# A change to a kernel

A Trainium2 kernel in raw Bass. Each change is traced through the code before it is run; then its result is given, and at the end why.

## The inputs

From the reference program:

~~~python
D_MODEL = 1024
BATCH = 1
SEQ = 256
DEPTH = 1
D_MIX = D_MODEL
HEAD_DIM = 64
D_ATTN = D_MIX // 2
D_CONV = D_MIX - D_ATTN
N_HEADS = D_ATTN // HEAD_DIM
N_KV = 2
HPG = N_HEADS // N_KV
KV_DIM = N_KV * HEAD_DIM
N_MIX_GROUPS = D_MIX // HEAD_DIM
CONV_WIDTH = 3
CMP_LEN = 32
CMP_STRIDE = 16
CMP_HIDDEN = 256
SLC_LEN = 64
N_SELECT = 16
WINDOW = 512
Q_BLOCK = 128
N_BUCKETS = 32
MAX_DISTANCE = 128
N_GROUPS = 8
EXPERTS_PER_GROUP = 8
N_EXPERTS = N_GROUPS * EXPERTS_PER_GROUP
TOP_K = 2
D_EXPERT = D_MODEL // 2
MOE_BLOCK = 128
FORCED_SCORE = 1e4
EPS = 1e-6
N_IN = D_ATTN + 6 * KV_DIM + 3 * N_HEADS + 3 * D_CONV
DEPTH_2 = 2
GRID_W = 64
CTX_LEN = 256
FOURIER_HEADS = 4
FOURIER_HEAD_DIM = D_MODEL // 8
FOURIER_WIDTH = FOURIER_HEADS * FOURIER_HEAD_DIM
N_Q_HEADS = (D_MODEL // 2) // HEAD_DIM
N_KV_HEADS = 2
GQA_GROUP = N_Q_HEADS // N_KV_HEADS
ATTN_WIDTH = N_Q_HEADS * HEAD_DIM
KV_WIDTH = N_KV_HEADS * HEAD_DIM
Q_END = FOURIER_WIDTH + ATTN_WIDTH
WINDOW_2 = 128
def setup_inputs(seed=0):
    out = dict(first_inputs(seed))
    for name, value in second_inputs(seed + 1).items():
        if name != "x":
            out[name + "_2"] = value
    return out
def setup_inputs(seed=0):
    import zlib
    import numpy as np
    out = dict(_drawn_inputs(seed))
    spreads = {}
    factors = {'b_ada': 3.81,
     'norm1_w': 5.698,
     'q_norm_w': 8.0,
     'k_norm_w': 8.0,
     'cmp_pos_k': 8.0,
     'cmp_pos_v': 3.447,
     'out_norm_w': 7.807,
     'norm2_w': 8.0,
     'b_group': 8.0,
     'b_expert': 8.0,
     'ctx_2': 3.863,
     'norm_mix_g_2': 10.471,
     'norm_ffn_g_2': 9.528,
     'attn_sink_2': 8.0,
     'ada_b_2': 2.675,
     'pool_scale_2': 5.573}
    for name, (base, spread) in spreads.items():
        noise = np.random.default_rng([zlib.crc32(name.encode()), seed]).standard_normal(out[name].shape)
        drawn = base * np.exp(spread * noise) if base else spread * noise
        out[name] = jnp.asarray(drawn.astype(out[name].dtype))
    for name, factor in factors.items():
        out[name] = (out[name] * factor).astype(out[name].dtype)
    return out
~~~

## The kernel

This version passes the check below. Parts that the changes do not touch are left out, as marked.

~~~python
import math
from contextlib import ExitStack
import numpy as np
import concourse.bass as bass
from concourse import mybir
F32 = mybir.dt.float32
F32R = mybir.dt.float32r
I32 = mybir.dt.int32
ACT = mybir.ActivationFunctionType
ALU = mybir.AluOpType
AX = mybir.AxisListType
P = 128
T = 256
NT = T // P
D = 1024
KD = D // P
HD = 64
NH = 8
NKV = 2
PAIRS = NH // NKV
EPS = 1e-6
NEG = -1.0e30
SCALE = HD ** -0.5
CMP_STRIDE, CMP_LEN = 16, 32
NC = (T - CMP_LEN) // CMP_STRIDE + 1
LPAIRS = CMP_LEN // 2
CMP_HID = 256
NB = 32
TABW = 448
C1, C0 = 384, 416
# ... lines 31 to 40 left out
NS = 6
CHUNK = 4096
# ... lines 43 to 58 left out
for _n, _w in [("cosn", 512), ("sinn", 512), ("cosd", 128), ("nsind", 128), ("pool", 2048), ("rcos", 64),
               ("rsin", 64), ("wmask", 512)]:
# ... lines 61 to 69 stand in the diff
RE = RK + 1
RM = RE + 3 * E
RL1 = RM + 6
RMO = RL1 + 12
# ... lines 74 to 77 left out
class Chain:
    def __init__(self, eng, sem):
        self.eng, self.sem, self.n, self.i = eng, sem, 0, None
# ... lines 81 to 85 left out
    def enter(self, i, per):
        self.before, self.n, self.i, self.per = self.n, 0, i, per
    def leave(self, times):
        assert self.n == self.per, (self.n, self.per)
        self.n, self.i = self.before + times * self.per, None
def build(nc, A, out):
    with ExitStack() as ctx:
# ... lines 93 to 100 left out
        sem = lambda n: ctx.enter_context(nc.semaphore(n))
# ... lines 102 to 108 left out
        modrow = sb("modrow", [P, 3 * 1536])
# ... lines 110 to 121 left out
        ps = ctx.enter_context(nc.psum_tensor("ps", [P, 8, 512], F32))
        epsc = small[:, 0:1]
# ... lines 124 to 127 left out
        SS = small[:, 24:48]
        RS = small[:, 48:72]
        nM = small[:, 72:84].rearrange("p (h b i) -> p h b i", h=2, b=3)
        SM = small[:, 84:96].rearrange("p (h b i) -> p h b i", h=2, b=3)
        CO = small[:, 96:108].rearrange("p (h b i) -> p h b i", h=2, b=3)
        sd24 = small[:, 112:136]
        G3 = small[:, 136:184].rearrange("p (h b i) -> p h b i", h=8, b=3)
        sd2 = small[:, 184:186]
        def C(n):
            return con[:, CON[n][0]:CON[n][1]]
        def V(n):
            return vec[:, VEC[n][0]:VEC[n][1]]
        ident, ones, tri = C("ident"), C("ones"), C("tri")
# ... lines 141 to 147 left out
        ksv = take(512).rearrange("p (t n) -> p t n", t=NT)
        kwg = take(560).rearrange("p (t n) -> p t n", t=NT)
        kTs, kTw = take(256), take(256)
        zone = take(3104)
        bT = zone[:, 0:1024].rearrange("p (f t) -> p f t", f=4)
        cT = zone[:, 1024:2048].rearrange("p (f t) -> p f t", f=4)
        vT = zone[:, 2048:2048 + 4 * 258].rearrange("p (f t) -> p f t", f=4)
        L = zone[:, 0:4 * TABW].rearrange("p (a n) -> p a n", a=4)
        PTs = zone[:, 1792:2816].rearrange("p (h n) -> p h n", h=2)
        hTf = hT[:, :, :].rearrange("p k t -> p (k t)")
        PTw = hTf[:, 0:768].rearrange("p (h n) -> p h n", h=2)
        qT = hTf[:, 768:1024]
        qn = hTf[:, 1024:1280].rearrange("p (t h d) -> p t h d", t=2, h=2)
        xnf = xn[:, :, :].rearrange("p t d -> p (t d)")
        sq = xnf[:, 0:1024]
        attn = xnf[:, 0:1024].rearrange("p (i h d) -> p i h d", i=2, h=NH)
        Ot = xnf[:, 1024:1792].rearrange("p (h b i d) -> p h b i d", h=2, b=3, i=2)
        kvT2 = xnf[:, 1024:2048].rearrange("p (v g t) -> p v g t", v=2, g=2)
        blk = take(2 * LPAIRS * 2 * NC).rearrange("p (v m g n) -> p v m g n", v=2, m=LPAIRS, g=2)
        hidS = xnf[:, 1024:1536]
        hidT = xnf[:, 1536:1664].rearrange("p (v n) -> p v n", v=4)
        kcn = xnf[:, 1664:1792]
        vc = take(256).rearrange("p (i g d) -> p i g d", i=2, g=2)
        kcT = take(16)
        tab = take(NH * TABW).rearrange("p (h n) -> p h n", h=NH)
# ... lines 173 to 230 left out
        loaded = [sem(f"ring_loaded{s}") for s in range(NS)]
        ring_used = sem("ring_used")
        con_in, x_in, bias_in, bias2_in, tab_in, misc_in, btab_out, out_done = map(
            sem, ["con_in", "x_in", "bias_in", "bias2_in", "tab_in", "misc_in", "btab_out", "out_done"])
        zeroed, cond_ready = sem("zeroed"), sem("cond_ready")
        chainD, chainD2, chainA = sem("chain_dve"), sem("chain_dve2"), sem("chain_act")
# ... lines 237 to 243 stand in the diff
                  "kc_ready"])
        tabr_mm, tabr_ev = sem("tabr_mm"), sem("tabr_ev")
        head_ss, head_sd, k_n, k_tr, k_ready = map(sem, ["head_ss", "head_sd", "k_n", "k_tr", "k_ready"])
        q_normed = sem("q_normed")
        a_qn, a_qtr, a_qT, a_s, a_w, a_M, a_E, a_T, a_P, a_O, a_done = map(
            sem, ["a_qn", "a_qtr", "a_qT", "a_s", "a_w", "a_M", "a_E", "a_T", "a_P", "a_O", "a_done"])
        at_n, at_tr, at_mix = map(sem, ["at_n", "at_tr", "at_mix"])
        g_mm, g_ev = sem("g_mm"), sem("g_ev")
# ... lines 252 to 270 left out
        first, later = Signals("first"), Signals("later")
        ov_loaded = [sem(f"ov_loaded{s}") for s in range(NS)]
        ov_used = sem("ov_used")
        first.loaded, first.used, first.before = loaded, ring_used, NS + RE
        later.loaded, later.used, later.before = ov_loaded, ov_used, NS
        def chunk_slot(n):
            return ring[:, n % NS, :]
        def done(eng, n, i=None):
            eng.wait_ge(ring_used, NS + n + 1 if i is None else i * NS + (NS + n + 1))
# ... lines 280 to 283 left out
        def _(sp):
            def load(n, src, w, i=None, per=NS):
                sp.wait_ge(ring_used, n + 1 if i is None else i * per + (n + 1))
                sp.dma_start(chunk_slot(n)[:, 0:w], src).then_inc(loaded[n % NS], 16)
            sp.dma_start(con[:, :], A["con"]).then_inc(con_in, 16)
            sp.dma_start(vec[:, :], A["vec"]).then_inc(con_in, 16)
            sp.dma_start(x[:, :, :], A["x"].rearrange("(t p) d -> p t d", p=P)).then_inc(x_in, 16)
            span = lambda w, a, b: (w[:, KD * a:KD * b], KD * (b - a))
            front = {n: (A["w_ada"][c], CHUNK) for c, n in enumerate(RA)}
            front.update({n: span(A["w_in"], IN_CUTS[c], IN_CUTS[c + 1]) for c, n in enumerate(RW)})
# ... lines 294 to 305 stand in the diff
            def quad_loads(i):
                for n in range(UNITS):
                    first.units(sp, i, n - NS + 1)
                    src = A[("w1", "w3", "w2")[n // 4]][bass.ds(i, 1), n % 4].rearrange("q p n -> p (q n)")
                    sp.dma_start(chunk_slot(RE + n), src).then_inc(loaded[(RE + n) % NS], 16)
# ... lines 311 to 322 left out
            sp.wait_ge(ov_ready, 1)
            nov = sp.value_load(ovi[0:1, 2 * OVR:2 * OVR + 1], min_val=0, max_val=NOV)
            with sp.If(nov > 0):
                sp.wait_ge(ring_used, NS + RE + 3 * E)
                with sp.Fori(0, OVR // QD) as i:
                    overflow_loads(i)
                sp.wait_ge(ov_used, NS + 3 * OVR)
# ... lines 330 to 336 stand in the diff
                g = NF * l + c
                s, v = g % 2, 16 * (g // 2 + 1)
                if g < 2:
                    sp.wait_ge(ring_used, NS + (RMO - 3, RMO + 1)[g])
                else:
                    sp.wait_ge(f_h, 2 * g - 2 if i is None else i * 4 + (2 * g - 2))
                part = lambda w: (w[l][c] if i is None else
                                  w[l][bass.ds(i * 2 + c, 1)].rearrange("c p n -> p (c n)"))
                sp.dma_start(w13[s], part(A["f13"])).then_inc(w13_in[s], 16)
# ... lines 346 to 371 left out
        def _(act):
# ... lines 373 to 393 left out
            def norm_out(u, b0):
                act.wait_ge(nrm_tr, u + 1)
                act.wait_ge(mod_ready, u + 1 + (u > 3))
                for k in range(KD // 2, KD):
                    last = nc.scalar.activation(hT[:, k, :], ps[:, b0 + k // 2, (k % 2) * T:(k % 2 + 1) * T], ACT.Identity,
                                                scale=Acol[:, k:k + 1], bias=Bcol[:, k:k + 1])
# ... lines 400 to 408 left out
            for h in range(NH):
                src = btab[h, 127:127 + P * 383].rearrange("(p w) -> p w", w=383)[:, 0:256]
                act.dma_start(tab[:, h, 0:256], src).then_inc(tab_in, 16)
            act.dma_start(cw2[:, 0, :, :].rearrange("p j n -> p (j n)"), A["cmp_k_w2"]).then_inc(misc_in, 16)
            act.dma_start(cw2[:, 1, :, :].rearrange("p j n -> p (j n)"), A["cmp_v_w2"]).then_inc(misc_in, 16)
            act.dma_start(wr.rearrange("p k n -> p (k n)"), A["wr"]).then_inc(misc_in, 16)
            act.dma_start(brB[:, :], A["br"].partition_broadcast(P)).then_inc(misc_in, 16)
            act.wait_ge(zeroed, 6)
# ... lines 417 to 480 stand in the diff
            act.wait_ge(at_mix, 1)
            act.dma_start(conb, A["conb"]).then_inc(block2_in, 16)
            act.dma_start(sinkB, A["sink"].partition_broadcast(P)).then_inc(block2_in, 16)
            act.wait_ge(context_in, 16)
            for t in range(NT):
                last = nc.scalar.activation(xnf[:, 1024:2048], ctx_in[:, t, :], ACT.Square, accum_out=cssc[:, t:t + 1])
                link(last)
            nc.scalar.activation(cexc, cssc, ACT.Sqrt, scale=1.0 / D, bias=epsc).then_inc(cx_sd, 1)
            act.wait_ge(cx_tr, 1)
            act.wait_ge(cx_mod, 1)
            for k in range(KD):
                last = nc.scalar.activation(ctxT[:, k, :], ps[:, k // 2, (k % 2) * T:(k % 2 + 1) * T], ACT.Identity,
                                            scale=AcolC[:, k:k + 1], bias=BcolC[:, k:k + 1])
# ... lines 494 to 536 left out
            def queries2(i, u):
                if u:
                    act.wait_ge(b_qtr, i * 2 + 1)
                one = bass.ds(i * 2 + u, 1)
# ... lines 541 to 593 left out
        def _(dve):
            link = Chain(dve, chainD)
            tt, ts, stt = nc.vector.tensor_tensor, nc.vector.tensor_scalar, nc.vector.scalar_tensor_tensor
# ... lines 597 to 609 left out
            def high_w(n, w):
                dve.wait_ge(ring_used, n + 2)
                dve.wait_ge(loaded[n % NS], 16 * (n // NS + 1))
                high(ringR[:, (n + 1) % NS, 0:KD * w], chunk_slot(n)[:, 0:KD * w]).then_inc(loaded[(n + 1) % NS], 16)
            def low_w(n, w):
                dve.wait_ge(loaded[(n + 1) % NS], 16 * ((n + 1) // NS + 1))
                low(ringR[:, n % NS, 0:KD * w], chunk_slot(n)[:, 0:KD * w], ringR[:, (n + 1) % NS, 0:KD * w]
                    ).then_inc(w_low, 1)
            def split_w(n, w):
                high_w(n, w)
                low_w(n, w)
# ... lines 621 to 639 left out
            def ada_round(r, bank):
                done(dve, RA[4 * r + 3])
                m = modrow[:, r * 512:(r + 1) * 512]
                tt(m, ps[:, bank, :], m, ALU.add).then_inc(ada_ev, 1)
            norm(0)
            dve.wait_ge(bias_in, 16)
            ada_round(0, 0)
            columns(0, 0, 4, 2, 1)
            dve.wait_ge(col_ev, 1)
# ... lines 649 to 659 stand in the diff
                for g in range(2):
# ... lines 661 to 663 left out
            last.then_inc(win_dve, 1)
            dve.wait_ge(win_dve, 1)
            for v in range(2):
                pos = V("posk" if v == 0 else "posv")
                for g in range(2):
                    for half in range(2):
                        src = kvT2[:, v, g, 16 * half:16 * half + 240].rearrange("p (n m) -> p m n", m=16)[:, 0:16:2, :]
# ... lines 671 to 703 stand in the diff
            link(last)
            for j in (1, 0):
                for f in range(4):
# ... lines 707 to 799 stand in the diff
            at3 = attn.rearrange("p j h d -> p (j h) d")
# ... lines 801 to 807 stand in the diff
            for j in range(4):
                last = ts(mixT[:, j, :], ps[:, 2 + j // 2, (j % 2) * T:(j % 2 + 1) * T], V("outn")[:, j:j + 1], None, ALU.mult)
            last.then_inc(at_mix, 1)
            nc.vector.memset(Ye, 0.0).then_inc(acc_zero, 1)
            stt(AcolC, ctxcol[:, 8:16], 1.0, V("nmix0"), ALU.add, ALU.mult)
# ... lines 813 to 1118 left out
        def _(pe):
            mm, tr = nc.tensor.matmul, nc.tensor.transpose
# ... lines 1121 to 1123 left out
            def ada_chunk(n, bank, s, cset, i=None):
                arrived(n, i)
                w = ring_view(n, KD)
                for k in range(KD):
                    for j in range(4):
                        last = mm(ps[32 * j:32 * j + 32, bank + s // 4, (s % 4) * P:(s % 4 + 1) * P], cond[:, cset, k, :],
                                  w[:, k, j * P:(j + 1) * P], start=(k == 0), stop=(k == KD - 1))
                last.then_inc(ring_used, 1)
# ... lines 1132 to 1166 left out
            def product(o, h, w, h_first, split):
                for n, (a, b) in enumerate(((0, 0), (1, 0), (0, 1))):
                    if split and n:
                        pe.wait_ge(*split[n - 1])
                    for k in range(KD):
                        ops = (h[a](k), w[b](k))
                        last = mm(o, *(ops if h_first else ops[::-1]), start=(n == 0 and k == 0),
                                  stop=(n == 2 and k == KD - 1))
# ... lines 1175 to 1181 stand in the diff
                for t in range(NT):
# ... lines 1183 to 1188 stand in the diff
                wH, wL = parts_of(n, w)
                for f in range(tiles):
                    c = slice(f * P, (f + 1) * P)
                    last = product(ps[:, b0 + f // 2, (f % 2) * T:(f % 2 + 1) * T],
                                   (lambda k: hh[:, k, :], lambda k: hl[:, k, :]),
# ... lines 1194 to 1259 stand in the diff
                        mm(ps[:, b0 + h, 0:256], qT[r, P:T], kT[r, :], start=True, stop=True)
                        last = mm(ps[:, b0 + h, 256:384], qT[r, 0:P], kT[r, 0:P], start=True, stop=True)
                        if b == 0:
# ... lines 1263 to 1270 stand in the diff
                            last = tr(ps[:, b0 + h, c * P:(c + 1) * P], L[:, 2 * b + h, c * P:(c + 1) * P], ident)
# ... lines 1272 to 1280 stand in the diff
                        mm(o(0, ii), PTs[0:47, h, 384:512], vc[0:47, ii, h, :], start=True, stop=True)
                    for b, (PT, kv) in enumerate(((PTs, ksv), (PTw, kwg))):
                        vv = [kv[:, t, P + h * HD:P + (h + 1) * HD] for t in range(NT)]
                        mm(o(1 + b, 0), PT[:, h, 0:P], vv[0], start=True, stop=False)
# ... lines 1285 to 1310 stand in the diff
            def project_out(n0, src, b0, ks, first, tiles=(0, 1), parts=(0, 1)):
# ... lines 1312 to 1645 left out
    kn = a["k_norm_w"][0]
# ... lines 1647 to 1679 left out
    A = {k: nc.dram_tensor(f"in_{k}", v.shape, F32, kind="ExternalInput").ap() for k, v in arrays.items()}
# ... lines 1681 to 1684 left out
~~~

## The check

Each version is built for the chip and then run in the instruction-level simulator with its race detector on. The run must end, and the outputs must be finite and agree with the reference within bounds. A version can fail by a data race, a semaphore race, a deadlock, NaN or inf, wrong values, a read of memory that it has not written, or a refusal by the build. The simulator fills memory that was never written with NaN and refuses most reads of bytes that still belong to an earlier tile.

## Change 1, to the kernel above

~~~diff
--- before.py
+++ after.py
@@ -61,9 +61,9 @@
     CONB[_n] = (_at, _at + _w)
     _at += _w
 NCONB = _at
-RA = (0, 1, 2, 3, 12, 13, 14, 15, 20, 21, 24, 25)
-RW = (4, 6, 8, 10, 16, 18)
-RC = 22
+RA = (0, 1, 2, 3, 6, 7, 10, 11, 16, 17, 20, 21)
+RW = (24, 4, 22, 8, 14, 18)
+RC = 12
 RL0 = 26
 RO = RL0 + 12
 RK = RO + 2
@@ -237,7 +237,7 @@
         ada_ev, col_tr, col_ev = map(sem, ["ada_ev", "col_tr", "col_ev"])
         nrm_sq, nrm_xn, nrm_tr, nrm_hT = map(sem, ["nrm_sq", "nrm_xn", "nrm_tr", "nrm_hT"])
         x_new, mod_ready = sem("x_new"), sem("mod_ready")
-        win_act, win_dve = map(sem, ["win_act", "win_dve"])
+        win_act, win_dve, q_first = map(sem, ["win_act", "win_dve", "q_first"])
         cv_sq, cv_sum, cv_sd, cv_y, cv_mix = map(sem, ["cv_sq", "cv_sum", "cv_sd", "cv_y", "cv_mix"])
         blk_ready, hid_act, hidT_tr, hidT_ev, kc_mm, kc_n, kc_tr, kc_ready = map(
             sem, ["blk_ready", "hid_act", "hidT_tr", "hidT_ev", "kc_mm", "kc_n", "kc_tr",
@@ -294,12 +294,8 @@
             front.update({RC: (A["cmp_k_w1"], CHUNK), RC + 1: (A["cmp_v_w1"], CHUNK)})
             for n in sorted(front):
                 load(n, *front[n])
-            def ada_loads(l, n):
-                with sp.Fori(0, 2) as i:
-                    for s in range(NS):
-                        one = A["ada_w_2"][bass.ds(i * NS + (l * 12 + s), 1)]
-                        load(n + s, one.rearrange("c p n -> p (c n)"), CHUNK, i)
-            ada_loads(0, RL0)
+            for c in range(12):
+                load(RL0 + c, A["ada_w_2"][c], CHUNK)
             for c in range(2):
                 load(RO + c, A["w_out"][c], CHUNK)
             load(RK, *span(A["mix_in"], MIX_CUTS[2], MIX_CUTS[3]))
@@ -330,7 +326,10 @@
             sp.end_ifs()
             for c in range(3):
                 load(RM + 2 * c, *span(A["mix_in"], MIX_CUTS[c], MIX_CUTS[c + 1]))
-            ada_loads(1, RL1)
+            with sp.Fori(0, 2) as i:
+                for c in range(NS):
+                    one = A["ada_w_2"][bass.ds(i * NS + (12 + c), 1)]
+                    load(RL1 + c, one.rearrange("c p n -> p (c n)"), CHUNK, i)
             for c in range(2):
                 load(RMO + c, A["mix_out"][c], CHUNK)
             def ffn_step(l, c, i=None):
@@ -417,64 +416,69 @@
             for l in range(1, 3):
                 act.dma_start(modrow[0:P:32, l * 1536:(l + 1) * 1536], A["adab"][l]).then_inc(bias2_in, 16)
             act.dma_start(modrow[1:P:32, 1536:3072], A["adab"][1]).then_inc(bias2_in, 16)
-            done(act, RW[0])
-            for t in range(NT):
-                last = nc.scalar.activation(q[:, t, :], ps[:, t, :], ACT.Copy)
-            last.then_inc(win_act, 1)
             done(act, RW[1])
             nc.scalar.activation(ksv, ps[:, 3, :].rearrange("p (t n) -> p t n", t=NT), ACT.Copy).then_inc(win_act, 1)
+            done(act, RW[3])
+            nc.scalar.activation(bT, ps[:, 0:2, :].rearrange("p b (f t) -> p (b f) t", f=2), ACT.Copy).then_inc(win_act, 1)
+            done(act, RC + 1)
+            nc.scalar.activation(hidS[0:30, :], ps[0:30, 7, :], ACT.Silu).then_inc(hid_act, 1)
+            done(act, RW[4])
+            nc.scalar.activation(cT, ps[:, 4:6, :].rearrange("p b (f t) -> p (b f) t", f=2), ACT.Copy).then_inc(win_act, 1)
+            act.wait_ge(head_ss, 1)
+            nc.scalar.activation(sd24[0:NC, 0:2], SS[0:NC, 0:2], ACT.Sqrt, scale=1.0 / HD,
+                                 bias=epsc[0:NC]).then_inc(head_sd, 1)
+            act.wait_ge(cv_y, 1)
+            nc.scalar.activation(sq.rearrange("p (f t) -> p f t", f=4), cT, ACT.Square).then_inc(cv_sq, 1)
             done(act, RW[2])
             for t in range(NT):
-                last = nc.scalar.activation(kwg[:, t, :], ps[:, 4 + t, 0:280], ACT.Copy)
-            link(last)
+                last = nc.scalar.activation(kwg[:, t, :], ps[:, 2 + t, 0:280], ACT.Copy)
+            last.then_inc(win_act, 1)
+            act.wait_ge(cv_sum, 1)
+            nc.scalar.activation(sq, ps[:, 0:2, :].rearrange("p b n -> p (b n)"), ACT.Sqrt, scale=1.0 / HD,
+                                 bias=epsc).then_inc(cv_sd, 1)
+            act.wait_ge(head_ss, 2)
+            nc.scalar.activation(sd24[:, 16:24], SS[:, 16:24], ACT.Sqrt, scale=1.0 / HD, bias=epsc).then_inc(head_sd, 1)
+            for t in range(NT):
+                if t == 0:
+                    act.wait_ge(q_first, 1)
+                else:
+                    done(act, RW[0])
+                nc.scalar.activation(q[:, t, :], ps[:, 4 + t, :], ACT.Copy).then_inc(win_act, 1)
+                act.wait_ge(head_ss, 3 + t)
+                nc.scalar.activation(sd24[:, 8 * t:8 * t + 8], SS[:, 8 * t:8 * t + 8], ACT.Sqrt, scale=1.0 / HD,
+                                     bias=epsc).then_inc(head_sd, 1)
+            q5 = q.rearrange("p t (h i d) -> p t h i d", h=2, d=HD)
+            def queries(u):
+                if u:
+                    act.wait_ge(a_qtr, u)
+                nc.scalar.activation(qn, q5[:, :, :, u:u + 1, :].rearrange("p t h i d -> p t h (i d)"), ACT.Copy
+                                     ).then_inc(a_qn, 1)
+            act.wait_ge(q_normed, 1)
+            queries(0)
+            act.wait_ge(win_act, 4)
             for t in range(NT):
                 last = nc.scalar.activation(
                     G3[:, :, :, 1 - t], kwg[:, t, 256:280].rearrange("p (h b) -> p h b", b=3), ACT.Sigmoid)
             last.then_inc(win_act, 1)
-            done(act, RW[3])
-            nc.scalar.activation(bT, ps[:, 6:8, :].rearrange("p b (f t) -> p (b f) t", f=2), ACT.Copy).then_inc(win_act, 1)
-            done(act, RW[4])
-            nc.scalar.activation(cT, ps[:, 0:2, :].rearrange("p b (f t) -> p (b f) t", f=2), ACT.Copy).then_inc(win_act, 1)
-            act.wait_ge(head_ss, 1)
-            nc.scalar.activation(sd24, SS, ACT.Sqrt, scale=1.0 / HD, bias=epsc).then_inc(head_sd, 1)
-            act.wait_ge(cv_y, 1)
-            nc.scalar.activation(sq.rearrange("p (f t) -> p f t", f=4), cT, ACT.Square).then_inc(cv_sq, 1)
-            act.wait_ge(cv_sum, 1)
-            nc.scalar.activation(sq, ps[:, 0:2, :].rearrange("p b n -> p (b n)"), ACT.Sqrt, scale=1.0 / HD,
-                                 bias=epsc).then_inc(cv_sd, 1)
-            done(act, RC + 1)
-            nc.scalar.activation(hidS[0:30, :], ps[0:30, 4, :], ACT.Silu).then_inc(hid_act, 1)
-            act.wait_ge(head_ss, 2)
-            nc.scalar.activation(sd24[0:NC, 0:2], SS[0:NC, 0:2], ACT.Sqrt, scale=1.0 / HD,
-                                 bias=epsc[0:NC]).then_inc(head_sd, 1)
-            q5 = q.rearrange("p t (h i d) -> p t h i d", h=2, d=HD)
-            def queries(i, u):
-                if u:
-                    act.wait_ge(a_qtr, i * 2 + 1)
-                one = bass.ds(i * 2 + u, 1)
-                nc.scalar.activation(qn, q5[:, :, :, one, :].rearrange("p t h i d -> p t h (i d)"), ACT.Copy
-                                     ).then_inc(a_qn, 1)
-            act.wait_ge(q_normed, 1)
-            with act.Fori(0, PAIRS // 2) as i:
-                queries(i, 0)
-                queries(i, 1)
-                for u in range(2):
-                    act.wait_ge(a_M, i * 2 + (u + 1))
-                    for a in range(4):
-                        h, b = a % 2, 1 + a // 2
-                        for ii, (lo, hi) in enumerate([(0, 256), (256, 384)]):
-                            nc.scalar.activation(L[:, a, lo:hi], L[:, a, lo:hi], ACT.Exp, bias=nM[:, h, b, ii:ii + 1],
-                                                 accum_out=SM[:, h, b, ii:ii + 1])
-                    for h in range(2):
-                        for ii, lo in enumerate([C1, C0]):
-                            last = nc.scalar.activation(L[:, h, lo:lo + NC], L[:, h, lo:lo + NC], ACT.Exp,
-                                                        bias=nM[:, h, 0, ii:ii + 1], accum_out=SM[:, h, 0, ii:ii + 1])
-                    last.then_inc(a_E, 1)
-                    act.wait_ge(a_T, i * 4 + (2 * u + 2))
-                    nc.scalar.activation(PTw, ps[:, 4:6, 0:384], ACT.Copy).then_inc(a_P, 1)
+            for u in range(PAIRS):
+                if u + 1 < PAIRS:
+                    queries(u + 1)
+                act.wait_ge(a_M, u + 1)
+                for a in range(4):
+                    h, b = a % 2, 1 + a // 2
+                    for ii, (lo, hi) in enumerate([(0, 256), (256, 384)]):
+                        nc.scalar.activation(L[:, a, lo:hi], L[:, a, lo:hi], ACT.Exp, bias=nM[:, h, b, ii:ii + 1],
+                                             accum_out=SM[:, h, b, ii:ii + 1])
+                for h in range(2):
+                    for ii, lo in enumerate([C1, C0]):
+                        last = nc.scalar.activation(L[:, h, lo:lo + NC], L[:, h, lo:lo + NC], ACT.Exp,
+                                                    bias=nM[:, h, 0, ii:ii + 1], accum_out=SM[:, h, 0, ii:ii + 1])
+                last.then_inc(a_E, 1)
+                act.wait_ge(a_T, 2 * u + 2)
+                nc.scalar.activation(PTw, ps[:, 4:6, 0:384], ACT.Copy).then_inc(a_P, 1)
             act.wait_ge(a_done, PAIRS)
             act.dma_start(ctx_in, A["ctx"].rearrange("(t p) d -> p t d", p=P)).then_inc(context_in, 16)
-            act.wait_ge(head_ss, 3)
+            act.wait_ge(head_ss, 5)
             nc.scalar.activation(sd24[:, 0:16], SS[:, 0:16], ACT.Sqrt, scale=1.0 / HD, bias=epsc).then_inc(head_sd, 1)
             act.wait_ge(g_mm, 1)
             nc.scalar.activation(gB[:, :], ps[:, 0:2, :].rearrange("p b n -> p (b n)"), ACT.Copy).then_inc(g_ev, 1)
@@ -649,11 +653,9 @@
             modulation(modcol[:, 0, :], V("norm1"))
             norm_out(0, 4)
             high_h(1, 2)
-            high_w(RW[0], 512)
+            high_w(RW[1], 512)
             low_h(1)
-            low_w(RW[0], 512)
-            split_w(RW[1], 512)
-            split_w(RW[2], 280)
+            low_w(RW[1], 512)
             split_w(RW[3], 512)
             done(dve, RW[1])
             for v in range(2):
@@ -671,33 +673,48 @@
                         last = tt(blk[:, v, 8 * half:8 * half + 8, g, :], src,
                                   pos[:, 8 * half:8 * half + 8].unsqueeze(2).to_broadcast([P, 8, NC]), ALU.add)
             last.then_inc(blk_ready, 1)
+            def head_squares(n, kk):
+                k4 = kk[:, :, 0:P]
+                s4 = xnf[:, 1792:2048]
+                link(tt(s4.rearrange("p (t n) -> p t n", t=NT), k4, k4, ALU.mult))
+                link(nc.vector.tensor_reduce(SS[:, 16 + 4 * n:20 + 4 * n], s4.rearrange("p (h d) -> p h d", d=HD), AX.X,
+                                             ALU.add))
+            dve.wait_ge(win_act, 1)
+            dve.wait_ge(blk_ready, 1)
+            head_squares(0, ksv)
+            split_w(RW[4], 512)
+            ada_round(1, 6)
+            dve.wait_ge(tab_in, 32 + 16 * NH)
+            link(tt(tab[:, :, 0:256], tab[:, :, 0:256], C("cmask").unsqueeze(1).to_broadcast([P, NH, 256]), ALU.add))
+            nc.vector.tensor_copy(tab[:, :, 256:384], tab[:, :, 128:256])
+            nc.vector.memset(tab[:, :, C0 + 7:C0 + NC], NEG)
+            nc.vector.tensor_copy(tab[:, :, C0:C0 + 7], tab[:, :, 159:256:16])
+            link(nc.vector.tensor_copy(tab[:, :, C1:C1 + NC], tab[:, :, 31:256:16]))
+            split_w(RW[5], 512)
+            dve.wait_ge(hidT_tr, 1)
+            nc.vector.tensor_copy(hidT[:, :, 0:30], ps[:, 7, 384:512].rearrange("p (v n) -> p v n", v=4)[:, :, 0:30]
+                                  ).then_inc(hidT_ev, 1)
+            dve.wait_ge(kc_mm, 1)
+            kc = ps[0:NC, 7, 0:128]
+            dve.wait_ge(zeroed, 5)
+            nc.vector.tensor_copy(vc[0:NC, 0, :, :], ps[0:NC, 7, 128:256].rearrange("p (g d) -> p g d", g=2))
+            nc.vector.tensor_copy(vc[32:32 + NC, 1, :, :], ps[32:32 + NC, 7, 128:256].rearrange("p (g d) -> p g d", g=2))
+            link(nc.vector.tensor_copy(kcn[0:NC, :], kc))
+            link(tt(hidS[0:NC, 0:128], kcn[0:NC, :], kcn[0:NC, :], ALU.mult))
+            nc.vector.tensor_reduce(SS[0:NC, 0:2], hidS[0:NC, 0:128].rearrange("p (g d) -> p g d", g=2), AX.X,
+                                    ALU.add).then_inc(head_ss, 1)
+            dve.wait_ge(head_sd, 1)
+            link(nc.vector.reciprocal(sd24[0:NC, 2:4], sd24[0:NC, 0:2]))
+            tt(kcn[0:NC, :].rearrange("p (g d) -> p g d", g=2), kcn[0:NC, :].rearrange("p (g d) -> p g d", g=2),
+               sd24[0:NC, 2:4].unsqueeze(2).to_broadcast([NC, 2, HD]), ALU.mult).then_inc(kc_n, 1)
+            split_w(RW[2], 280)
+            kn = V("kn")
+            dve.wait_ge(kc_tr, 1)
+            ts(kcT[:, 0:NC], ps[:, 7, 256:256 + NC], kn[:, 0:1], None, ALU.mult).then_inc(kc_ready, 1)
+            done(dve, RW[5])
             dve.wait_ge(win_act, 3)
-            qh = q.rearrange("p t (h d) -> p (t h) d", d=HD)
-            sq3 = sq.rearrange("p (h d) -> p h d", d=HD)
-            link(tt(sq3, qh, qh, ALU.mult))
-            link(nc.vector.tensor_reduce(SS[:, 0:16], sq3, AX.X, ALU.add))
-            for n, kk in enumerate((ksv, kwg)):
-                k4 = kk[:, :, 0:P]
-                s4 = sq[:, 0:256].rearrange("p (t n) -> p t n", t=2)
-                link(tt(s4, k4, k4, ALU.mult))
-                link(nc.vector.tensor_reduce(SS[:, 16 + 4 * n:20 + 4 * n], sq3[:, 0:4, :], AX.X, ALU.add))
-            dve.sem_inc(head_ss, 1)
-            split_w(RW[4], 512)
-            ada_round(1, 4)
-            split_w(RW[5], 512)
-            dve.wait_ge(head_sd, 1)
-            link(nc.vector.reciprocal(RS, sd24))
-            for n, kk in enumerate((ksv, kwg)):
-                for t in range(NT):
-                    k3 = kk[:, t, 0:P].rearrange("p (g d) -> p g d", g=2)
-                    r = RS[:, 16 + 4 * n + 2 * t:18 + 4 * n + 2 * t].unsqueeze(2).to_broadcast([P, 2, HD])
-                    last = tt(k3, k3, r, ALU.mult)
-            last.then_inc(k_n, 1)
-            tt(qh, qh, RS[:, 0:16].unsqueeze(2).to_broadcast([P, 16, HD]), ALU.mult).then_inc(q_normed, 1)
-            done(dve, RW[5])
-            dve.wait_ge(win_act, 5)
             dve.wait_ge(zeroed, 3)
-            link(tt(vT[:, :, 2:258], ps[:, 2:4, :].rearrange("p b (f t) -> p (b f) t", f=2), cT, ALU.mult))
+            link(tt(vT[:, :, 2:258], ps[:, 0:2, :].rearrange("p b (f t) -> p (b f) t", f=2), cT, ALU.mult))
             cw = V("conv").rearrange("p (j f) -> p j f", j=3)
             for f in range(4):
                 last = ts(cT[:, f, :], vT[:, f, 2:258], cw[:, 2, f:f + 1], None, ALU.mult)
@@ -707,93 +724,99 @@
                     last = stt(cT[:, f, :], vT[:, f, j:j + T], cw[:, j, f:f + 1], cT[:, f, :], ALU.mult, ALU.add)
                 link(last)
             tt(cT, cT, bT, ALU.mult).then_inc(cv_y, 1)
-            dve.wait_ge(k_tr, 1)
-            kn = V("kn")
-            ts(kTs, ps[:, 7, 0:256], kn[:, 1:2], None, ALU.mult)
-            ts(kTw, ps[:, 7, 256:512], kn[:, 2:3], None, ALU.mult).then_inc(k_ready, 1)
+            split_w(RW[0], 512)
+            ada_round(2, 6)
+            dve.wait_ge(win_act, 4)
+            head_squares(1, kwg)
+            dve.sem_inc(head_ss, 1)
+            dve.wait_ge(head_sd, 2)
+            link(nc.vector.reciprocal(RS[:, 16:24], sd24[:, 16:24]))
+            for n, kk in enumerate((ksv, kwg)):
+                for t in range(NT):
+                    k3 = kk[:, t, 0:P].rearrange("p (g d) -> p g d", g=2)
+                    r = RS[:, 16 + 4 * n + 2 * t:18 + 4 * n + 2 * t].unsqueeze(2).to_broadcast([P, 2, HD])
+                    last = tt(k3, k3, r, ALU.mult)
+            last.then_inc(k_n, 1)
             dve.wait_ge(cv_sd, 1)
             link(nc.vector.reciprocal(sq, sq))
+            qs = xnf[:, 1024:1536].rearrange("p (h d) -> p h d", d=HD)
+            for t in range(NT):
+                qt = q[:, t, :].rearrange("p (h d) -> p h d", d=HD)
+                h8 = slice(8 * t, 8 * t + 8)
+                dve.wait_ge(win_act, 5 + t)
+                link(tt(qs, qt, qt, ALU.mult))
+                nc.vector.tensor_reduce(SS[:, h8], qs, AX.X, ALU.add).then_inc(head_ss, 1)
+                dve.wait_ge(head_sd, 3 + t)
+                link(nc.vector.reciprocal(RS[:, h8], sd24[:, h8]))
+                last = tt(qt, qt, RS[:, h8].unsqueeze(2).to_broadcast([P, 8, HD]), ALU.mult)
+            last.then_inc(q_normed, 1)
+            dve.wait_ge(k_tr, 1)
+            ts(kTs, ps[:, 2, 0:256], kn[:, 1:2], None, ALU.mult)
+            ts(kTw, ps[:, 2, 256:512], kn[:, 2:3], None, ALU.mult).then_inc(k_ready, 1)
+            done(dve, RW[0])
             for f in range(4):
                 last = stt(mixT[:, 4 + f, :], cT[:, f, :], V("outn")[:, 4 + f:5 + f], sq[:, f * T:(f + 1) * T], ALU.mult,
                            ALU.mult)
             last.then_inc(cv_mix, 1)
-            dve.wait_ge(hidT_tr, 1)
-            nc.vector.tensor_copy(hidT[:, :, 0:30], ps[:, 6, 384:512].rearrange("p (v n) -> p v n", v=4)[:, :, 0:30]
-                                  ).then_inc(hidT_ev, 1)
-            dve.wait_ge(kc_mm, 1)
-            kc = ps[0:NC, 6, 0:128]
-            dve.wait_ge(zeroed, 5)
-            nc.vector.tensor_copy(vc[0:NC, 0, :, :], ps[0:NC, 6, 128:256].rearrange("p (g d) -> p g d", g=2))
-            nc.vector.tensor_copy(vc[32:32 + NC, 1, :, :], ps[32:32 + NC, 6, 128:256].rearrange("p (g d) -> p g d", g=2))
-            link(nc.vector.tensor_copy(kcn[0:NC, :], kc))
-            link(tt(hidS[0:NC, 0:128], kcn[0:NC, :], kcn[0:NC, :], ALU.mult))
-            nc.vector.tensor_reduce(SS[0:NC, 0:2], hidS[0:NC, 0:128].rearrange("p (g d) -> p g d", g=2), AX.X,
-                                    ALU.add).then_inc(head_ss, 1)
-            dve.wait_ge(head_sd, 2)
-            link(nc.vector.reciprocal(sd24[0:NC, 2:4], sd24[0:NC, 0:2]))
-            tt(kcn[0:NC, :].rearrange("p (g d) -> p g d", g=2), kcn[0:NC, :].rearrange("p (g d) -> p g d", g=2),
-               sd24[0:NC, 2:4].unsqueeze(2).to_broadcast([NC, 2, HD]), ALU.mult).then_inc(kc_n, 1)
-            ada_round(2, 5)
-            dve.wait_ge(kc_tr, 1)
-            ts(kcT[:, 0:NC], ps[:, 6, 256:256 + NC], kn[:, 0:1], None, ALU.mult).then_inc(kc_ready, 1)
-            dve.wait_ge(tab_in, 32 + 16 * NH)
-            link(tt(tab[:, :, 0:256], tab[:, :, 0:256], C("cmask").unsqueeze(1).to_broadcast([P, NH, 256]), ALU.add))
-            nc.vector.tensor_copy(tab[:, :, 256:384], tab[:, :, 128:256])
-            nc.vector.memset(tab[:, :, C0 + 7:C0 + NC], NEG)
-            nc.vector.tensor_copy(tab[:, :, C0:C0 + 7], tab[:, :, 159:256:16])
-            nc.vector.memset(L[:, 0:2, C1 + NC:C0], 0.0)
-            link(nc.vector.tensor_copy(tab[:, :, C1:C1 + NC], tab[:, :, 31:256:16]))
+            dve.wait_ge(cv_mix, 1)
+            link(nc.vector.memset(L[:, 0:2, C1 + NC:C0], 0.0))
             tab4 = tab.rearrange("p (h i) n -> p h i n", h=2)
             G4 = G3.rearrange("p (h i) b j -> p h i (b j)", h=2)
             attn5 = attn.rearrange("p j (h i) d -> p h j i d", h=2)
             COf = CO.rearrange("p h b j -> p h (b j)")
             split = lambda ap: ap.rearrange("p h (j n) -> p h j n", j=2)[:, :, :, 0:NC]
-            def logits(i, u):
-                dve.wait_ge(a_qtr, i * 2 + (u + 1))
+            def logits(u):
+                dve.wait_ge(a_qtr, u + 1)
                 ts(qT, ps[:, 1, 256:512], V("qn"), SCALE, ALU.mult, ALU.mult).then_inc(a_qT, 1)
-                tb = tab4[:, :, bass.ds(i * 2 + u, 1), :].rearrange("p h i n -> p h (i n)")
-                dve.wait_ge(a_s, i * 2 + (u + 1))
+                tb = tab4[:, :, u, :]
+                dve.wait_ge(a_s, u + 1)
                 tt(L[:, 0:2, 0:384], ps[:, 2:4, 0:384], tb[:, :, 0:384], ALU.add)
                 tt(split(L[:, 0:2, C1:TABW]), split(ps[:, 2:4, C1:TABW]), split(tb[:, :, C1:TABW]), ALU.add)
-                dve.wait_ge(a_w, i * 2 + (u + 1))
+                dve.wait_ge(a_w, u + 1)
                 link(tt(L[:, 2:4, 0:384], ps[:, 4:6, 0:384], tb[:, :, 0:384], ALU.add))
                 Lb = L.rearrange("p (b h) n -> p h b n", b=2)
                 nc.vector.tensor_reduce(nM[:, :, 1:3, 0], Lb[:, :, :, 0:256], AX.X, ALU.max, negate=True)
                 nc.vector.tensor_reduce(nM[:, :, 1:3, 1], Lb[:, :, :, 256:384], AX.X, ALU.max, negate=True)
                 link(nc.vector.tensor_reduce(nM[:, :, 0, :], split(L[:, 0:2, C1:TABW]), AX.X, ALU.max, negate=True))
                 ts(nM[:, :, 0, :], nM[:, :, 0, :], -0.01 * NEG, None, ALU.min).then_inc(a_M, 1)
-            def probabilities(i, u):
-                dve.wait_ge(a_E, i * 2 + (u + 1))
+            def probabilities(u):
+                dve.wait_ge(a_E, u + 1)
                 link(ts(CO, SM, 1e-30, None, ALU.max))
                 link(nc.vector.reciprocal(CO, CO))
-                g = G4[:, :, bass.ds(i * 2 + u, 1), :].rearrange("p h i n -> p h (i n)")
-                link(tt(COf, COf, g, ALU.mult))
-                dve.wait_ge(a_T, i * 4 + (2 * u + 1))
+                dve.wait_ge(win_act, 7)
+                link(tt(COf, COf, G4[:, :, u, :], ALU.mult))
+                dve.wait_ge(a_T, 2 * u + 1)
                 nc.vector.tensor_copy(PTs[:, :, 0:384], ps[:, 2:4, 0:384])
                 nc.vector.tensor_copy(PTs[0:47, :, 384:512], ps[0:47, 2:4, 384:512]).then_inc(a_P, 1)
-            def combined(i, u):
-                dve.wait_ge(a_O, i * 2 + (u + 1))
+            def combined(u):
+                dve.wait_ge(a_O, u + 1)
                 link(tt(Ot.rearrange("p h b j d -> p h (b j) d"), ps[:, 6:8, 0:384].rearrange("p h (c d) -> p h c d", d=HD),
                         COf.unsqueeze(3).to_broadcast([P, 2, 6, HD]), ALU.mult))
                 link(tt(Ot[:, :, 0], Ot[:, :, 0], Ot[:, :, 1], ALU.add))
-                one = bass.ds(i * 2 + u, 1)
-                tt(attn5[:, :, :, one, :].rearrange("p h j i d -> p h j (i d)"), Ot[:, :, 0], Ot[:, :, 2], ALU.add
-                   ).then_inc(a_done, 1)
+                tt(attn5[:, :, :, u, :], Ot[:, :, 0], Ot[:, :, 2], ALU.add).then_inc(a_done, 1)
+            def ada_half(n):
+                done(dve, RL0 + NS * n + NS - 1)
+                m = modrow[:, 1536 + n * 768:1536 + (n + 1) * 768]
+                tt(m, ps[:, 0:2, :].rearrange("p b n -> p (b n)")[:, 0:768], m, ALU.add).then_inc(ada_ev, 1)
             def ada_sums(l, n, i, bank):
                 done(dve, n + NS - 1, i)
                 m = modrow[:, bass.ds(i * 768 + l * 1536, 768)]
                 tt(m, ps[:, bank:bank + 2, :].rearrange("p b n -> p (b n)")[:, 0:768], m, ALU.add).then_inc(ada_ev, 1)
             dve.wait_ge(bias2_in, 48)
-            with dve.Fori(0, PAIRS // 2) as i:
-                link.enter(i, 14)
-                logits(i, 0)
-                probabilities(i, 0)
-                logits(i, 1)
-                combined(i, 0)
-                probabilities(i, 1)
-                ada_sums(1, RL0, i, 0)
-                combined(i, 1)
-            link.leave(PAIRS // 2)
+            logits(0)
+            probabilities(0)
+            logits(1)
+            combined(0)
+            ada_half(0)
+            probabilities(1)
+            logits(2)
+            combined(1)
+            probabilities(2)
+            logits(3)
+            combined(2)
+            probabilities(3)
+            ada_half(1)
+            combined(3)
             columns(0, 4, 8, 0, 2)
             columns(1, 0, 8, 2, 3)
             dve.wait_ge(a_done, PAIRS)
@@ -801,7 +824,7 @@
             sqa = zone[:, 0:1024].rearrange("p (h d) -> p h d", d=HD)
             link(tt(sqa, at3, at3, ALU.mult))
             nc.vector.tensor_reduce(SS[:, 0:16], sqa, AX.X, ALU.add).then_inc(head_ss, 1)
-            dve.wait_ge(head_sd, 3)
+            dve.wait_ge(head_sd, 5)
             link(nc.vector.reciprocal(RS[:, 0:16], sd24[:, 0:16]))
             tt(at3, at3, RS[:, 0:16].unsqueeze(2).to_broadcast([P, 16, HD]), ALU.mult).then_inc(at_n, 1)
             dve.wait_ge(at_tr, 1)
@@ -1175,7 +1198,7 @@
                 return last
             def low_parts(use, part):
                 return ((h_split, 2 * use), (w_low, part))
-            def tokens(n, w, cols, banks, split):
+            def tokens(n, w, cols, banks, split, first=None):
                 arrived(n + 1)
                 wH, wL = parts_of(n, w)
                 c = slice(cols, cols + banks[0].shape[1])
@@ -1183,6 +1206,8 @@
                     q = slice(t * P, (t + 1) * P)
                     last = product(banks[t], (lambda k: hh[:, k, q], lambda k: hl[:, k, q]),
                                    (lambda k: wH[:, k, c], lambda k: wL[:, k, c]), True, split if t == 0 else None)
+                    if first is not None and t == 0:
+                        last.then_inc(first, 1)
                 return last
             def features(n, w, tiles, b0, split):
                 arrived(n + 1)
@@ -1194,66 +1219,71 @@
                                    (lambda k: wH[:, k, c], lambda k: wL[:, k, c]), False, split if f == 0 else None)
                 return last
             pe.wait_ge(h_split, 1)
-            tokens(RW[0], 512, 0, [ps[:, t, :] for t in range(NT)], low_parts(1, 1)).then_inc(ring_used, 2)
-            features(RW[1], 512, 2, 2, low_parts(1, 2))
+            features(RW[1], 512, 2, 2, low_parts(1, 1))
             tokens(RW[1], 512, 256, [ps[:, 3, t * 256:(t + 1) * 256] for t in range(NT)], None).then_inc(ring_used, 2)
-            tokens(RW[2], 280, 0, [ps[:, 4 + t, 0:280] for t in range(NT)], low_parts(1, 3)).then_inc(ring_used, 2)
-            features(RW[3], 512, 4, 6, low_parts(1, 4)).then_inc(ring_used, 2)
-            pe.wait_ge(win_act, 3)
-            for c in range(4):
-                ada_chunk(RA[4 + c], 4, c, 0)
-            features(RW[4], 512, 4, 0, low_parts(1, 5)).then_inc(ring_used, 2)
-            pe.wait_ge(win_dve, 1)
-            features(RW[5], 512, 4, 2, low_parts(1, 6)).then_inc(ring_used, 2)
-            ada_chunk(RA[8], 5, 0, 0)
-            pe.wait_ge(k_n, 1)
-            pe.wait_ge(win_act, 4)
-            for n, kk in enumerate((ksv, kwg)):
-                for t in range(NT):
-                    last = tr(ps[:, 7, n * T + t * P:n * T + (t + 1) * P], kk[:, t, 0:P], ident)
-            last.then_inc(k_tr, 1)
-            ada_chunk(RA[9], 5, 1, 0)
-            pe.wait_ge(cv_sq, 1)
-            for f in range(4):
-                last = mm(ps[:, f // 2, (f % 2) * T:(f % 2 + 1) * T], C("bd"), sq[:, f * T:(f + 1) * T], start=True,
-                          stop=True)
-            last.then_inc(cv_sum, 1)
+            ada_chunk(RA[4], 6, 0, 0)
+            ada_chunk(RA[5], 6, 1, 0)
+            features(RW[3], 512, 4, 0, low_parts(1, 2)).then_inc(ring_used, 2)
+            ada_chunk(RA[6], 6, 2, 0)
+            ada_chunk(RA[7], 6, 3, 0)
             pe.wait_ge(blk_ready, 1)
-            pe.wait_ge(ada_ev, 2)
             for v in range(2):
                 arrived(RC + v)
                 w = ring_view(RC + v, LPAIRS)
                 for m in range(LPAIRS):
-                    last = mm(ps[0:30, 4, v * CMP_HID:(v + 1) * CMP_HID], blk[:, v, m, :, :].rearrange("p g n -> p (g n)"),
+                    last = mm(ps[0:30, 7, v * CMP_HID:(v + 1) * CMP_HID], blk[:, v, m, :, :].rearrange("p g n -> p (g n)"),
                               w[:, m, :], start=(m == 0), stop=(m == LPAIRS - 1))
                 last.then_inc(ring_used, 1)
-            ada_chunk(RA[10], 5, 2, 0)
+            features(RW[4], 512, 4, 4, low_parts(1, 3)).then_inc(ring_used, 2)
             pe.wait_ge(hid_act, 1)
             for v in range(4):
-                last = tr(ps[:, 6, 384 + v * 32:384 + v * 32 + 30], hidS[0:30, v * P:(v + 1) * P], ident[0:30, 0:30])
+                last = tr(ps[:, 7, 384 + v * 32:384 + v * 32 + 30], hidS[0:30, v * P:(v + 1) * P], ident[0:30, 0:30])
             last.then_inc(hidT_tr, 1)
+            pe.wait_ge(ada_ev, 2)
+            ada_chunk(RA[8], 6, 0, 0)
+            ada_chunk(RA[9], 6, 1, 0)
             pe.wait_ge(hidT_ev, 1)
             pe.wait_ge(misc_in, 64)
             for v in range(2):
                 for p0 in ((0,) if v == 0 else (0, 32)):
                     for g in range(2):
                         for j in range(2):
-                            last = mm(ps[p0:p0 + NC, 6, v * P + g * HD:v * P + (g + 1) * HD],
+                            last = mm(ps[p0:p0 + NC, 7, v * P + g * HD:v * P + (g + 1) * HD],
                                       hidT[:, 2 * v + j, g * NC:(g + 1) * NC], cw2[:, v, j, :], start=(j == 0),
                                       stop=(j == 1))
             last.then_inc(kc_mm, 1)
-            ada_chunk(RA[11], 5, 3, 0)
+            pe.wait_ge(win_act, 2)
+            features(RW[5], 512, 4, 0, low_parts(1, 4)).then_inc(ring_used, 2)
             pe.wait_ge(kc_n, 1)
-            tr(ps[:, 6, 256:256 + NC], kcn[0:NC, :], ident[0:NC, 0:NC]).then_inc(kc_tr, 1)
+            tr(ps[:, 7, 256:256 + NC], kcn[0:NC, :], ident[0:NC, 0:NC]).then_inc(kc_tr, 1)
+            ada_chunk(RA[10], 6, 2, 0)
+            ada_chunk(RA[11], 6, 3, 0)
+            pe.wait_ge(win_dve, 1)
+            tokens(RW[2], 280, 0, [ps[:, 2 + t, 0:280] for t in range(NT)], low_parts(1, 5)).then_inc(ring_used, 2)
+            pe.wait_ge(cv_sq, 1)
+            for f in range(4):
+                last = mm(ps[:, f // 2, (f % 2) * T:(f % 2 + 1) * T], C("bd"), sq[:, f * T:(f + 1) * T], start=True,
+                          stop=True)
+            last.then_inc(cv_sum, 1)
+            pe.wait_ge(win_act, 3)
+            tokens(RW[0], 512, 0, [ps[:, 4 + t, :] for t in range(NT)], low_parts(1, 6), q_first).then_inc(ring_used, 2)
+            pe.wait_ge(k_n, 1)
+            for n, kk in enumerate((ksv, kwg)):
+                for t in range(NT):
+                    last = tr(ps[:, 2, n * T + t * P:n * T + (t + 1) * P], kk[:, t, 0:P], ident)
+            last.then_inc(k_tr, 1)
+            pe.wait_ge(cv_sd, 1)
+            pe.wait_ge(ada_ev, 3)
             pe.wait_ge(kc_ready, 1)
-            pe.wait_ge(k_ready, 1)
-            def queries(i, u):
-                pe.wait_ge(a_qn, i * 2 + (u + 1))
+            def queries(u):
+                pe.wait_ge(a_qn, u + 1)
                 for t in range(NT):
                     last = tr(ps[:, 1, 256 + t * P:256 + (t + 1) * P], qn[:, t, :, :].rearrange("p h d -> p (h d)"), ident)
                 last.then_inc(a_qtr, 1)
-            def scores(i, u):
-                pe.wait_ge(a_qT, i * 2 + (u + 1))
+            def scores(u):
+                pe.wait_ge(a_qT, u + 1)
+                if u:
+                    pe.wait_ge(a_P, 2 * u)
                 for b, (kT, b0) in enumerate(((kTs, 2), (kTw, 4))):
                     for h in range(2):
                         r = slice(64 * h, 64 * h + 64)
@@ -1263,8 +1293,8 @@
                             mm(ps[:, b0 + h, C1:C1 + NC], qT[r, P:T], kcT[r, 0:NC], start=True, stop=True)
                             last = mm(ps[:, b0 + h, C0:C0 + NC], qT[r, 0:P], kcT[r, 0:NC], start=True, stop=True)
                     last.then_inc((a_s, a_w)[b], 1)
-            def transposes(i, u):
-                pe.wait_ge(a_E, i * 2 + (u + 1))
+            def transposes(u):
+                pe.wait_ge(a_E, u + 1)
                 for b, b0 in enumerate((2, 4)):
                     for h in range(2):
                         for c in range(3):
@@ -1272,9 +1302,10 @@
                         if b == 0:
                             last = tr(ps[0:47, b0 + h, 384:512], L[:, h, C1:C1 + 47], ident)
                     last.then_inc(a_T, 1)
-            def values(i, u):
+            def values(u):
+                pe.wait_ge(a_P, 2 * u + 2)
                 if u:
-                    pe.wait_ge(a_done, i * 2 + 1)
+                    pe.wait_ge(a_done, u)
                 for h in range(2):
                     o = lambda b, ii: ps[:, 6 + h, (2 * b + ii) * HD:(2 * b + ii + 1) * HD]
                     for ii in range(2):
@@ -1285,26 +1316,26 @@
                         mm(o(1 + b, 0), PT[:, h, P:2 * P], vv[1], start=False, stop=True)
                         last = mm(o(1 + b, 1), PT[:, h, 2 * P:3 * P], vv[0], start=True, stop=True)
                 last.then_inc(a_O, 1)
-            pe.wait_ge(cv_sd, 1)
-            with pe.Fori(0, PAIRS // 2) as i:
-                ada = lambda s: ada_chunk(RL0 + s, 0, s, 1, i)
-                pe.wait_ge(ada_ev, i + 3)
-                queries(i, 0)
-                ada(0)
-                scores(i, 0)
-                ada(1)
-                ada(2)
-                transposes(i, 0)
-                queries(i, 1)
-                ada(3)
-                pe.wait_ge(a_P, i * 4 + 2)
-                scores(i, 1)
-                values(i, 0)
-                ada(4)
-                transposes(i, 1)
-                ada(5)
-                pe.wait_ge(a_P, i * 4 + 4)
-                values(i, 1)
+            ada = lambda n: ada_chunk(RL0 + n, 0, n % NS, 1)
+            ada(0)
+            ada(1)
+            pe.wait_ge(k_ready, 1)
+            for u in range(PAIRS):
+                if u == 0:
+                    queries(0)
+                scores(u)
+                if u:
+                    values(u - 1)
+                if u == 2:
+                    pe.wait_ge(ada_ev, 4)
+                ada(2 + 2 * u)
+                ada(3 + 2 * u)
+                transposes(u)
+                if u + 1 < PAIRS:
+                    queries(u + 1)
+            ada(10)
+            ada(11)
+            values(PAIRS - 1)
             pe.wait_ge(ada_ev, 5)
             columns(0, 4, 8, 0)
             columns(1, 0, 8, 2)
~~~

### Trace

1. Hunks in order.
- `RA`, `RW`, `RC`: ring positions renumbered, 0 to 25 still covered.
- `q_first`: new semaphore.
- SP: the first 12 `ada_w_2` loads are unrolled; the later twelve keep a loop.
- ACT: evacuations reordered and moved to other banks; `win_act` now counts ksv 1, bT 2, cT 3, kwg 4, q 5 and 6, G3 7; attention unrolled over u = 0..3.
- DVE: splits, key squares, table edits, compression, convolution and q normalisation reordered; `head_ss`/`head_sd` reach 5; `ada_half` replaces `ada_sums` in attention.
- PE: new product order and banks, attention unrolled, `ada_ev` waits moved.

2. Ring order. PE consumes 4-5, 6, 7, 8-9, 10, 11, 12, 13, 14-15, 16, 17, 18-19, 20, 21, 22-23, 24-25, then 26 to 37: strictly ascending. `done` waits for `NS + n + 1`. For 8 that is 15: the count is 14 after chunk 7, then 16. For 14 it is 21: 20, then 22. For 24 it is 31: 30, then 32. Each threshold is met only by its own product.

3. Splits. `high_w` waits `ring_used >= n+2`. For 14 that is 16, met after chunks 8-9. For 18 it is 20, after chunk 13. For 22 it is 24, after chunk 17. For 24 it is 26, after 18-19. In every case PE reaches that count without needing the split itself. DVE splits 4, 8, 14, 18, 22, 24 and PE asks for `w_low` 1 to 6 in the same order.

4. Banks in the front part. RW[3] fills 0-1, and ACT reads them into bT. RW[5] refills them after `pe.wait_ge(win_act, 2)`. DVE reads them into vT before `cv_y`, which leads to `cv_sq` and then the `bd` matmuls. RW[4] fills 4-5; RW[0] waits `win_act` 3. RW[2] fills 2-3 after `win_dve` and the earlier `win_act` 2. Key transposes enter bank 2 after `k_n`, which follows `win_act` 4. Bank 6 is reused only after `ada_ev` 2. Bank 7 goes through `hid_act`, `hidT_ev` and `kc_n`. All are closed by waits.

5. Does ACT read q's first bank too soon? `q_first` sits on the last matmul for t = 0, bank 4, while PE continues in bank 5; t = 1 waits `done(act, RW[0])`. Different banks, both ordered.

6. SBUF reuse. hidS is xnf 1024:1536, written after the RC products, which waited `blk_ready`, so kvT2 is dead. `s4` is 1792:2048, clear of hidT and kcn. `qs` reuses hidS after `hidT_tr` and DVE's own later use. qn in hTf is written after `q_normed`, hence after both RW[0] outputs. The `L` memset waits `cv_mix`, when bT and cT are finished.

7. Head counters. `head_ss` increments: kc 1, keys 2, q 3 and 4, attention output 5. ACT waits 1, 2, 3+t, 5. DVE waits `head_sd` 1, 2, 3+t, 5. The lone `dve.sem_inc` follows a `link`, so it is not an early signal. G3 is read after `win_act` 7.

8. Is there a cycle in attention? At u=0 PE runs queries, scores, chunks 2-3, transposes(0), queries(1). At u=1, scores(1) needs `a_P` 2; values(0), chunks 4-5, transposes(1), queries(2). DVE runs logits(0), probabilities(0), logits(1), combined(0), `ada_half(0)`, probabilities(1), logits(2). `ada_half(0)` needs chunk 31, `ring_used` 38, given before transposes(1). At u=2, scores(2) needs `a_P` 4, from probabilities(1) and ACT's PTw. On the last trip chunks 36-37 precede values(3), and `ada_half(1)` needs only those chunks. No cycle.

9. Attention buffers. PTs for u=1 is written after combined(0), hence after values(0). PTw for u=1 waits `a_T` 4, behind values(0) on PE. qT is rewritten after `a_qtr` u+2, behind scores(u). CO is rewritten after combined. These close.

10. Bank 1 has two tenants. `ada(n)` calls `ada_chunk(RL0+n, 0, n % NS, 1)`, so s = 4, 5 write bank 1 columns 0:256. Queries write `ps[:, 1, 256 + t*P...]`. Do chunks 4-5 collide with DVE's qT read? scores(1) first waits `a_qT` 2, and chunks 10-11 follow scores(3) with `a_qT` 4. That direction is closed.

11. The other direction: `ada_half(0)` reads `ps[:, 0:2, :]`, first 768 columns, so bank 1 columns 0:256. PE after chunk 5 runs transposes(1), then queries(2), writing bank 1 columns 256:512 on all partitions. What holds queries(2) behind the DVE read?
- transposes(1) waits `a_E` 2, from ACT after `a_M` 2. `a_M` 2 is in logits(1), before combined(0) and `ada_half(0)` in DVE's program.
- queries(2) waits `a_qn` 3, from ACT at u=1 after `a_qtr` 2.
- The next DVE-dependent increments, probabilities(1) and `a_qT` 3, are awaited only later, in scores(2).
- `if u == 2: pe.wait_ge(ada_ev, 4)` stands before ada(6), after queries(2), scores(2) and values(1).
So nothing orders them. The removed loop had `pe.wait_ge(ada_ev, i + 3)` before `queries(i, 0)`; at i = 1 that was exactly this guard.

12. Do disjoint columns save it? The Trainium skill's PSUM page says a TensorE write against a VectorE read in the same bank and quadrant collides even at disjoint columns, and asks for guarding by bank and quadrant. Both accesses cover all four quadrants of bank 1.

13. Must they overlap in time? transposes(1) is 14 transposes, and `ada_half(0)` can begin when chunk 5 ends, so a typical run may separate them. That is timing, not order: DVE may still be in combined(0). A detector that only compares overlap in time could miss it.

14. Remaining places. `ada_half(1)` reads banks 0-1 after chunk 11; PE then only writes banks 6-7 and waits `ada_ev` 5 before columns. ada(6) is guarded by `ada_ev` 4. Chunks 0-1 in bank 0 follow `cv_sd`. Hidden later users of these semaphores cannot be judged.

15. Weighing: arithmetic, counts and progress hold. The one fault found is the unordered pair on bank 1, PE queries(2) writing against DVE `ada_half(0)` reading. The forecast is a data race by PSUM bank conflict; the doubt is whether the detector flags disjoint columns when their times happen to be apart.

Verdict before the run: it fails with a data race (chance of passing: 33 in 100).

### Result

The version failed with a data race.

~~~text
PsumBankConflict: PSUM bank conflict (core 0): PE WRITE(ps) and the earlier DVE READ(ps) both use PSUM bank 1, partitions 0-31, and nothing orders them: the earlier instruction is DVE instruction #122 and engine PE is only synchronized with DVE instructions through #118.
Prior Instruction I-1414 : DVE TensorTensor wait:S[ring_used]>=38 out=[dt.float32@modrow_set+1536:[[4608, 128], [1, 768]]] in=[dt.float32@ps_set:[[4096, 128], [1, 768]], dt.float32@modrow_set+1536:[[4608, 128], [1, 768]]] op=AluOpType.add  update:S[ada_ev]++1
Current Instruction I-3770 :  PE Matmult wait:S[a_qn]>=3 out=[dt.float32@ps_set+768:[[4096, 128], [1, 128]]] in=[dt.float32@con_set:[[1448, 128], [1, 128]], dt.float32@hT_set+1024:[[2048, 128], [1, 128]]] start_tensor_calc=True stop_tensor_calc=True is_transpose=True tile_size=(128, 128) tile_position=(0, 0) 
~~~

## Trying a fix

Step 11 found it: I-1414 is `ada_half(0)` (`ring_used` 38), I-3770 the first `queries(2)` transpose (`a_qn` 3, offset 768: bank 1, column 256). PE knows DVE through #118, not #122. The `ada_ev` 4 wait belongs before `queries(2)`, where it still guards `ada(6)`.

~~~diff
--- before.py
+++ after.py
@@ -1327,9 +1327,9 @@
                 if u:
                     values(u - 1)
-                if u == 2:
-                    pe.wait_ge(ada_ev, 4)
                 ada(2 + 2 * u)
                 ada(3 + 2 * u)
                 transposes(u)
+                if u == 1:
+                    pe.wait_ge(ada_ev, 4)
                 if u + 1 < PAIRS:
                     queries(u + 1)
~~~

The wait puts `queries(2)` and every later PE write to banks 0 and 1 behind the first half's read. It cannot lock: `ada_half(0)` needs `values(0)` and chunk 31, both issued by PE earlier at u = 1. `ada_ev` counts rounds 1 to 3, then halves 4 and 5. The later half is covered by the wait for 5. The remaining risk is a second fault after attention, partly in left-out lines. Chance of passing: 85 in 100.

The patched version passed the check.

The pass confirms that the order was what was missing, and that no second fault showed behind it in the simulator; the patched version was not run on a chip. The patch cures the fault. It gives up the chance for `queries(2)`, and for what waits on it, to run beside `ada_half(0)`, and it moves the guard for `ada(6)` without losing it. The printed code shows no other place to mend: the second half's read is followed by the wait for `ada_ev` 5.

## Why change 1 failed

The deciding rule is the one that step 12 takes from the Trainium skill's PSUM page: order accesses by bank and quadrant, since disjoint columns still collide. Before the change, the wait at the head of each trip of the loop held back all of that trip's queries, not only its chunks. By that page the two accesses collide on a chip when they overlap in time, with an error and mostly wrong data in the read; whether they overlap there in this schedule was not tested.

The trace in hindsight. The forecast was right. Step 11 decided it, with step 12 supplying the bank rule. Step 13's count of 14 transposes in `transposes(1)` holds, and the doubt in steps 13 and 15 is settled: the checker works from order, and reports disjoint columns of one bank. Step 7's remark on `link` rests on `Chain` lines left out. Step 14 left hidden later users open; the patched version shows no failure there in the simulator.

To carry over. When a wait is moved later, as here in unrolling a loop, check every instruction that the old position held back, not only the one that overwrites the same bytes. Accesses of two engines to one PSUM bank and quadrant count even when their columns are disjoint.
